# A change to a kernel

A Trainium2 kernel in Tile for eight cores. Each change is traced through the code before it is run; then its result is given, and at the end why.

## The inputs

From the reference program:

~~~python
D_MODEL = 1024
BATCH = 1
SEQ = 512
DEPTH = 2
CHUNK = 64
N_MIXERS = 2
N_CONV_LAYERS = (DEPTH + 1) // 2
N_SSD_LAYERS = DEPTH // 2
N_MOD = 6
EPS = 1e-6
SC_WIDTH = 3
M_EXPAND = 2
M_D_INNER = M_EXPAND * D_MODEL
M_HEAD_DIM = 64
M_N_HEADS = M_D_INNER // M_HEAD_DIM
M_N_GROUPS = 8
M_HEADS_PER_GROUP = M_N_HEADS // M_N_GROUPS
M_D_STATE = 128
M_CONV_WIDTH = 4
M_CONV_DIM = M_D_INNER + 2 * M_N_GROUPS * M_D_STATE
M_IN_DIM = M_D_INNER + M_CONV_DIM + M_N_HEADS
SSD_CHUNK = CHUNK
D_FF = -(-8 * D_MODEL // (3 * 256)) * 256
kernel_name = "hybrid_shortconv_ssd_streaming_trunk"
_drawn_inputs = setup_float32
def setup_float32(seed: int = 0) -> dict:
    key = jax.random.key(0)
    ks = jax.random.split(key, 20)
    f32 = jnp.float32
    nrm = lambda k, shape, scale: jax.random.normal(k, shape, f32) * scale
    dt_init = jnp.exp(jax.random.uniform(ks[11], (N_SSD_LAYERS, M_N_HEADS), f32,
                                         np.log(1e-3), np.log(1e-1)))
    return {
        "x": nrm(ks[0], (BATCH, SEQ, D_MODEL), 1.0),
        "c": nrm(ks[1], (BATCH, D_MODEL), 1.0),
        "ada_w": nrm(ks[2], (D_MODEL, DEPTH * N_MOD * D_MODEL), 0.5 * D_MODEL ** -0.5),
        "ada_b": nrm(ks[3], (DEPTH * N_MOD * D_MODEL,), 0.02),
        "norm_g": 1.0 + nrm(ks[4], (DEPTH, 4, D_MODEL), 0.02),
        "a_w_in": nrm(ks[5], (N_CONV_LAYERS, D_MODEL, 3 * D_MODEL), D_MODEL ** -0.5),
        "a_conv_w": nrm(ks[6], (N_CONV_LAYERS, SC_WIDTH, D_MODEL), SC_WIDTH ** -0.5),
        "a_w_out": nrm(ks[7], (N_CONV_LAYERS, D_MODEL, D_MODEL), D_MODEL ** -0.5),
        "m_w_in": nrm(ks[8], (N_SSD_LAYERS, D_MODEL, M_IN_DIM), D_MODEL ** -0.5),
        "m_conv_w": nrm(ks[9], (N_SSD_LAYERS, M_CONV_WIDTH, M_CONV_DIM), M_CONV_WIDTH ** -0.5),
        "m_conv_b": nrm(ks[10], (N_SSD_LAYERS, M_CONV_DIM), 0.02),
        "m_dt_bias": dt_init + jnp.log(-jnp.expm1(-dt_init)),
        "m_a_log": jnp.log(jax.random.uniform(ks[12], (N_SSD_LAYERS, M_N_HEADS), f32, 1.0, 16.0)),
        "m_d": 1.0 + nrm(ks[13], (N_SSD_LAYERS, M_N_HEADS), 0.1),
        "m_norm_g": 1.0 + nrm(ks[14], (N_SSD_LAYERS, M_D_INNER), 0.02),
        "m_w_out": nrm(ks[15], (N_SSD_LAYERS, M_D_INNER, D_MODEL), M_D_INNER ** -0.5),
        "f_w_in": nrm(ks[16], (DEPTH, D_MODEL, 2 * D_FF), D_MODEL ** -0.5),
        "f_w_out": nrm(ks[17], (DEPTH, D_FF, D_MODEL), D_FF ** -0.5),
    }
def setup_float32(seed=0):
    import zlib
    import numpy as np
    out = dict(_drawn_inputs(seed))
    spreads = {}
    factors = {'norm_g': 2.715, 'm_conv_b': 8.0, 'm_d': 28.264, 'm_norm_g': 42.831}
    for name, (base, spread) in spreads.items():
        noise = np.random.default_rng([zlib.crc32(name.encode()), seed]).standard_normal(out[name].shape)
        drawn = base * np.exp(spread * noise) if base else spread * noise
        out[name] = __import__('jax').numpy.asarray(drawn.astype(out[name].dtype))
    for name, factor in factors.items():
        out[name] = (out[name] * factor).astype(out[name].dtype)
    return out
def setup_inputs():
    return {k: jnp.asarray(v).astype(jnp.bfloat16) for k, v in setup_float32(0).items()}
~~~

## The kernel

This version passes the check below.

~~~python
from concourse import mybir, bass
F32 = mybir.dt.float32
BF = mybir.dt.bfloat16
I32 = mybir.dt.int32
ALU = mybir.AluOpType
ACTF = mybir.ActivationFunctionType
AX = mybir.AxisListType
G8 = [list(range(8))]
ET = mybir.EngineType
CORES = ("core_a", "core_b", "hbm")
P = 128
T = 512
NPC = 2
PT = T // NPC
ST = PT // 8
CH = 128
NCH = PT // CH
FF = 352
EPS = 1e-6
def input_shard_spec():
    return {
        "c": (None, CORES),
        "ada_w": (CORES, None),
        "a_conv_w": (None, None, CORES),
        "a_w_out": (None, CORES, None),
        "m_dt_bias": (None, CORES),
        "m_a_log": (None, CORES),
        "m_d": (None, CORES),
        "m_norm_g": (None, CORES),
        "m_w_out": (None, CORES, None),
        "f_w_out": (None, CORES, None),
    }
def kernel(tc, ins, outs):
    from contextlib import ExitStack
    nc = tc.nc
    out = outs[0]
    V, A, PE, PL, SP = nc.vector, nc.scalar, nc.tensor, nc.gpsimd, nc.sync
    with ExitStack() as es:
        es.enter_context(nc.allow_low_precision("bf16 matmul operands"))
        es.enter_context(nc.allow_non_contiguous_dma("small vectors"))
        const = es.enter_context(tc.tile_pool(name="const", bufs=1))
        wp = es.enter_context(tc.tile_pool(name="w", bufs=1))
        big = es.enter_context(tc.tile_pool(name="big", bufs=1))
        wk = es.enter_context(tc.tile_pool(name="wk", bufs=1))
        pmm = es.enter_context(tc.tile_pool(name="pmm", bufs=6, space=bass.MemoryType.PSUM))
        pch = es.enter_context(tc.tile_pool(name="pch", bufs=1, space=bass.MemoryType.PSUM))
        def mm_bank(dt=F32):
            n = 512 if dt == F32 else 1024
            return pmm.tile([P, n], dt, name="mm")
        cvec = const.tile([P, 1], BF, name="cvec")
        v1 = const.tile([96, P], BF, name="v1")
        v2 = const.tile([96, P], BF, name="v2")
        with tc.manual_schedule(engines={ET.Activation}):
            A.dma_start(out=cvec[:], in_=ins["c"][0, :].rearrange("(p o) -> p o", o=1))
            A.preload_act_table_set("natural_log_exp_and_others")
            A.dma_start(out=v1[:], in_=ins["ada_b"][:].rearrange("(j q) -> j q", q=P))
            A.dma_start(out=v2[0:64, :], in_=ins["norm_g"][:, :, :].rearrange("i n (f q) -> (i n f) q", q=P))
            A.dma_start(out=v2[64:67, :], in_=ins["a_conv_w"][0, :, :])
        pid = SP.partition_id()
        queue = []
        depth = [4]
        mixing = [False]
        def load(out, in_):
            i = SP.dma_start(out=out, in_=in_)
            if len(queue) >= depth[0]:
                tc.add_manual_dep(i.ins, queue[-depth[0]].ins.name,
                                  mybir.DependencyInfo(mybir.DependencyClass.Sync, mybir.DependencyReason.DATA),
                                  reason="short load queue")
            queue.append(i)
            if mixing[0]:
                issue_small()
        smalls = []
        def small(out, in_):
            smalls.append((out, in_))
        def issue_small():
            if smalls:
                o, i = smalls.pop(0)
                SP.dma_start(out=o, in_=i)
        for k in range(2):
            small(v2[67 + 4 * k:71 + 4 * k, :],
                         ins["m_conv_w"][0, :, bass.ds(pid * 256 + k * P, P)])
        for k in range(2):
            small(v2[75 + 4 * k:79 + 4 * k, :],
                         ins["m_conv_w"][0, :, bass.ds(pid * P + 2048 + 1024 * k, P)])
        small(v2[83:85, :], ins["m_norm_g"][0, :].rearrange("(j q) -> j q", q=P))
        cb0 = const.tile([1, 4, P], BF, name="cb0")
        small(cb0[0:1, 0:2, :],
                     ins["m_conv_b"][0:1, bass.ds(pid * 256, 256)].rearrange("o (j q) -> o j q", q=P))
        for k in range(2):
            small(cb0[0:1, 2 + k, :], ins["m_conv_b"][0:1, bass.ds(pid * P + 2048 + 1024 * k, P)])
        dtb = const.tile([P, 4], BF, name="dtb")
        small(dtb[:], ins["m_dt_bias"][0:1, :].to_broadcast([P, 4]))
        alog = const.tile([P, 4], BF, name="alog")
        small(alog[:], ins["m_a_log"][0:1, :].to_broadcast([P, 4]))
        dsk = const.tile([P, 2], BF, name="dsk")
        dv = ins["m_d"][0, :].rearrange("(b h) -> h b", h=2)
        for h in range(2):
            small(dsk[64 * h:64 * h + 64, :], dv[h:h + 1, :].to_broadcast([64, 2]))
        ada = wp.tile([P, 96, P], BF, name="ada", tag="sh1")
        adav = ins["ada_w"][:, :].rearrange("p (j q) -> p j q", q=P)
        def load_ada(lo, hi):
            for j in range(lo, hi, 8):
                load(ada[:, j:j + 8, :], adav[:, j:j + 8, :])
        xboth = wp.tile([P, 8, 1024], BF, name="xboth", tag="sh0")
        xin = xboth[:, 0:4, :]
        xn = xboth[:, 4:8, :]
        xv = ins["x"][0, :, :].rearrange("(k p) d -> p k d", p=P)
        load(xin[:, 0, :], xv[:, 0, :])
        load_ada(0, 8)
        load(xin[:, 1, :], xv[:, 1, :])
        load_ada(8, 16)
        load(xin[:, 2, :], xv[:, 2, :])
        load(xin[:, 3, :], xv[:, 3, :])
        wa = wp.tile([P, 8, 3, P], BF, name="wa")
        for b in (1, 2, 0):
            for kh in range(2):
                load(wa[:, 4 * kh:4 * kh + 4, b, :],
                             ins["a_w_in"][0, 512 * kh:512 * kh + 512, bass.ds(pid * P + b * 1024, P)].rearrange("(k p) q -> p k q", p=P))
        load_ada(16, 48)
        wao = wp.tile([P, 8, P], BF, name="wao")
        load(wao[:], ins["a_w_out"][0, :, :].rearrange("p (f q) -> p f q", q=P))
        xo = const.tile([ST * NPC, 1024], BF, name="xo")
        for q in range(NPC):
            load(xo[q * ST:(q + 1) * ST, :], ins["x"][0, bass.ds(pid * ST + q * PT, ST), :])
        load_ada(48, 96)
        wfi, wfo = [], []
        def load_ffn(i):
            w = wp.tile([P, 8, 2, FF], BF, name=f"wfi{i}")
            for kh in range(2):
                for b in range(2):
                    load(w[:, 4 * kh:4 * kh + 4, b, :],
                                 ins["f_w_in"][i, 512 * kh:512 * kh + 512, bass.ds(pid * FF + b * 2816, FF)].rearrange("(k p) q -> p k q", p=P))
            wo = wp.tile([P, 3, 1024], BF, name=f"wfo{i}")
            for k in range(2):
                load(wo[:, k, :], ins["f_w_out"][i, k * P:(k + 1) * P, :])
            load(wo[0:96, 2, :], ins["f_w_out"][i, 256:352, :])
            wfi.append(w)
            wfo.append(wo)
        mixing[0] = True
        load_ffn(0)
        depth[0] = 3
        wm = wp.tile([P, 8, 772], BF, name="wm")
        def wmcol(lo, n, off):
            for kh in range(2):
                load(wm[:, 4 * kh:4 * kh + 4, lo:lo + n],
                             ins["m_w_in"][0, 512 * kh:512 * kh + 512, bass.ds(off, n)].rearrange("(k p) q -> p k q", p=P))
        wmcol(512, 128, pid * 128 + 4096)
        wmcol(640, 128, pid * 128 + 5120)
        wmcol(768, 4, pid * 4 + 6144)
        wmcol(256, 256, pid * 256 + 2048)
        wmcol(0, 256, pid * 256)
        wmo = wp.tile([P, 2, 1024], BF, name="wmo")
        for k in range(2):
            load(wmo[:, k, :], ins["m_w_out"][0, k * P:(k + 1) * P, :])
        load_ffn(1)
        while smalls:
            issue_small()
        ident = const.tile([P, P], BF, name="ident")
        PL.memset(ident[:], 0.0)
        PL.affine_select(out=ident[:], in_=ident[:], compare_op=ALU.not_equal, fill=1.0, base=0,
                         pattern=[[-1, P]], channel_multiplier=1)
        ident8 = const.tile([P, P], BF, name="ident8")
        V.tensor_scalar(out=ident8[:], in0=ident[:], scalar1=0.125, scalar2=None, op0=ALU.mult)
        onesm = const.tile([P, P], BF, name="onesm")
        V.memset(onesm[:], 1.0 / 1024.0)
        onesf = const.tile([P, P], F32, name="onesf")
        V.memset(onesf[:], 1.0)
        onesr = const.tile([1, PT], BF, name="onesr")
        V.memset(onesr[:], 1.0)
        epsc = const.tile([P, 1], F32, name="epsc")
        V.memset(epsc[:], EPS)
        trif = const.tile([P, P], F32, name="trif")
        trib = const.tile([P, P], BF, name="trib")
        neg = const.tile([P, 4, P], BF, name="neg")
        def ssd_consts():
            PL.affine_select(out=trif[:], in_=onesf[:], compare_op=ALU.is_ge, fill=0.0, base=0,
                             pattern=[[1, P]], channel_multiplier=-1)
            PL.memset(neg[:], 0.0)
            for h in range(4):
                PL.affine_select(out=neg[:, h, :], in_=neg[:, h, :], compare_op=ALU.is_ge, fill=-1e30, base=0,
                                 pattern=[[1, P]], channel_multiplier=-1)
            V.tensor_copy(trib[:], trif[:])
        def rsqrt(dst, ms, tmp):
            A.activation(out=tmp, in_=ms, func=ACTF.Ln, bias=epsc[:])
            A.activation(out=dst, in_=tmp, func=ACTF.Exp, scale=-0.5)
        def sigmoid(t, src):
            A.activation(out=t, in_=src, func=ACTF.Exp, scale=-1.0)
            A.activation(out=t, in_=t, func=ACTF.Ln, bias=1.0)
            A.activation(out=t, in_=t, func=ACTF.Exp, scale=-1.0)
        csg = const.tile([P, 1], F32, name="csg")
        with tc.high_priority():
            sigmoid(csg[:], cvec[:])
        sc = const.tile([P, 1], BF, name="sc")
        PL.tensor_tensor(out=sc[:], in0=csg[:], in1=cvec[:], op=ALU.mult)
        vt = const.tile([P, 192], F32, name="vt")
        modt = const.tile([P, 96], F32, name="modt")
        allps = {}
        def mod_send(lo, hi):
            n = hi - lo
            pm = mm_bank()
            PE.matmul(pm[:, 0:n], lhsT=v1[:], rhs=ident8[0:96, lo:hi], start=True, stop=False)
            for j in range(lo, hi):
                PE.matmul(pm[:, j - lo:j - lo + 1], lhsT=ada[:, j, :], rhs=sc[:], start=False, stop=j == hi - 1)
            part = const.tile([P, n], F32, name=f"part{lo}")
            V.tensor_copy(part[:], pm[:, 0:n])
            allp = const.tile([P, 8, n], F32, name=f"allp{lo}")
            with tc.collective(replica_groups=G8, shared_outs=[allp[:]], sems=1, stream=f"m{lo}") as cc:
                inc = cc.remote_dma_broadcast_einops(allp[:], part[:], remote_sem=cc.sems[0], repeat="R p f -> S p R f")
                cc.wait_inc(cc.sems[0], inc, acquire=[allp[:]])
            allps[lo] = allp
        def mod_fin(lo, hi):
            allp = allps[lo]
            V.tensor_reduce(out=modt[:, lo:hi], in_=allp[:].rearrange("p r j -> p j r"), axis=AX.X, op=ALU.add)
        def mod_part(lo, hi):
            mod_send(lo, hi)
            mod_fin(lo, hi)
        def vec_transpose():
            pv = mm_bank(BF)
            PE.transpose(pv[:, 0:67], v2[0:67, :], ident[0:67, 0:67])
            V.tensor_copy(vt[:, 96:163], pv[:, 0:67])
        Sv = const.tile([P, 4, 8], F32, name="Sv")
        Gv = const.tile([P, 4, 8], F32, name="Gv")
        def modj(L, k):
            return modt[:, (L * 3 + k) * 8:(L * 3 + k + 1) * 8]
        def ng(L, post):
            o = 96 + ((L // 2) * 4 + (L % 2) * 2 + post) * 8
            return vt[:, o:o + 8]
        def mod_pre(L):
            V.scalar_tensor_tensor(out=Sv[:, L, :], in0=modj(L, 1), scalar=1.0, in1=ng(L, 0), op0=ALU.add, op1=ALU.mult)
        def mod_post(L):
            V.tensor_tensor(out=Gv[:, L, :], in0=modj(L, 2), in1=ng(L, 1), op=ALU.mult)
        hfull = [big.tile([P, 8, 8, ST], BF, name=f"h{q}") for q in range(NPC)]
        xr = [big.tile([P, 8, ST], F32, name=f"xr{q}") for q in range(NPC)]
        dga = const.tile([P, 3, P], BF, name="dga")
        ssq = const.tile([P, 4], F32, name="ssq")
        rst = const.tile([P, 4], F32, name="rst")
        rlt = const.tile([P, 4], F32, name="rlt")
        def xhat(k):
            V.tensor_scalar(out=xn[:, k, :], in0=xin[:, k, :], scalar1=rst[:, k:k + 1], scalar2=None, op0=ALU.mult)
        def flip(q):
            for fh in range(2):
                pt = mm_bank(BF)
                for i in range(4):
                    f = 4 * fh + i
                    for kk in range(2):
                        PE.transpose(pt[:, i * 256 + kk * P:i * 256 + (kk + 1) * P], xn[:, 2 * q + kk, f * P:(f + 1) * P], ident[:])
                pts[q, fh] = pt
        def first_h(q):
            for i in range(4):
                for fh in range(2):
                    f = 4 * fh + i
                    o = hin[q][fh][:, i, :]
                    s = pts[q, fh][:, i * 256:(i + 1) * 256]
                    if fh:
                        A.activation(out=o, in_=s, func=ACTF.Identity, scale=Sv[:, 0, f:f + 1], bias=modt[:, f:f + 1])
                    else:
                        V.tensor_scalar(out=o, in0=s, scalar1=Sv[:, 0, f:f + 1], scalar2=modt[:, f:f + 1],
                                        op0=ALU.mult, op1=ALU.add)
        def sqa(k):
            A.activation(out=xn[:, k, :], in_=xin[:, k, :], func=ACTF.Square, scale=1.0 / 32.0, accum_out=ssq[:, k:k + 1])
        pts = {}
        hin = [[wk.tile([P, 4, PT], BF, name=f"hi{q}{fh}", tag=f"hi{q}" if fh else f"sE{q}") for fh in range(2)] for q in range(NPC)]
        with tc.manual_schedule(engines={ET.Activation, ET.DVE, ET.PE}):
            sqa(0)
            V.scalar_tensor_tensor(out=xn[:, 1, :], in0=xin[:, 1, :], scalar=1.0 / 1024.0, in1=xin[:, 1, :],
                                   op0=ALU.mult, op1=ALU.mult, accum_out=ssq[:, 1:2])
            mod_send(0, 16)
            vec_transpose()
            rsqrt(rst[:, 0:2], ssq[:, 0:2], rlt[:, 0:2])
            sqa(2)
            sqa(3)
            xhat(0)
            xhat(1)
            flip(0)
            for k in range(3):
                V.tensor_scalar(out=dga[:, k, :], in0=ident[:], scalar1=vt[:, 160 + k:161 + k], scalar2=None, op0=ALU.mult)
            mod_fin(0, 16)
            mod_pre(0)
            first_h(0)
            rsqrt(rst[:, 2:4], ssq[:, 2:4], rlt[:, 2:4])
            xhat(2)
            xhat(3)
        def own_rows():
            pt = mm_bank(BF)
            for f in range(8):
                PE.transpose(pt[:, f * 64:(f + 1) * 64], xo[:, f * P:(f + 1) * P], ident[0:64, 0:64])
            for q in range(NPC):
                V.tensor_copy(xr[q][:], pt[:, 0:512].rearrange("p (f t) -> p f t", t=64)[:, :, q * ST:(q + 1) * ST])
        def y_partial(q, blocks):
            ys = wk.tile([P, 8, 8, ST], BF, name=f"ys{q}", tag=f"ys{q}")
            nb = len(blocks)
            pbs = {}
            passes = [range(nb)] if nb < 3 else [range(nb - 1), range(nb - 1, nb)]
            for ps in passes:
                for fp in range(4):
                    if fp not in pbs:
                        pbs[fp] = mm_bank()
                    for i in range(2):
                        f = fp * 2 + i
                        for n in ps:
                            w, rhs = blocks[n]
                            PE.matmul(pbs[fp][:, i * PT:(i + 1) * PT], lhsT=w(f), rhs=rhs,
                                      start=n == 0 and i == 0, stop=n == nb - 1 and i == 1)
                    if ps[-1] == nb - 1:
                        o = ys[:, :, 2 * fp:2 * fp + 2, :].rearrange("p r f t -> p f r t")
                        i_ = pbs[fp][:].rearrange("p (f r t) -> p f r t", f=2, t=ST)
                        if fp % 2:
                            V.tensor_copy(o, i_)
                        else:
                            A.copy(o, i_)
                    if not (fp == 3 and ps[-1] == nb - 1):
                        yield 0.27 * len(ps), 0.0
            return ys
        def a2a(q, ys):
            ya = wk.tile([P, 8, 8, ST], BF, name=f"ya{q}")
            with tc.collective(replica_groups=G8, shared_outs=[ya[:]], sems=1, stream=f"q{q}") as cc:
                inc = cc.remote_dma_broadcast_einops(
                    ya[:].rearrange("p r f t -> p r (f t)"), ys[:].rearrange("p r f t -> p r (f t)"),
                    remote_sem=cc.sems[0], rearrange="R p S e -> S p R e")
                cc.wait_inc(cc.sems[0], inc, acquire=[ya[:]])
            return ya
        def ag(q, hs):
            with tc.collective(replica_groups=G8, shared_outs=[hfull[q][:]], sems=1, stream=f"q{q}") as cc:
                inc = cc.remote_dma_broadcast_einops(
                    hfull[q][:].rearrange("p r f t -> p r (f t)"), hs[:].rearrange("p f t -> p (f t)"),
                    remote_sem=cc.sems[0], repeat="R p e -> S p R e")
                cc.wait_inc(cc.sems[0], inc, acquire=[hfull[q][:]])
        def bcf(ap):
            return ap.unsqueeze(2).to_broadcast([P, 8, ST])
        def bct(ap):
            return ap.unsqueeze(1).to_broadcast([P, 8, ST])
        def chain_body(L, q, ya):
            py = pch.tile([P, 512], F32, name=f"py{q}")
            pyv = py[:, 0:PT].rearrange("p (f t) -> p f t", t=ST)
            for s in range(8):
                PE.matmul(py[:, 0:PT], lhsT=ident[:], rhs=ya[:, s, :, :].rearrange("p f t -> p (f t)"),
                          start=s == 0, stop=s == 7)
            sq = wk.tile([P, 8, ST], BF, name=f"csq{q}")
            A.activation(out=sq[:], in_=pyv, func=ACTF.Square)
            gy = wk.tile([P, 8, ST], F32, name=f"cgy{q}")
            V.tensor_tensor(out=gy[:], in0=pyv, in1=bcf(Gv[:, L, :]), op=ALU.mult)
            yield 1.05, 0.7
            ms = py[:, PT:PT + ST]
            for f in range(8):
                PE.matmul(ms, lhsT=onesm[:], rhs=sq[:, f, :], start=f == 0, stop=f == 7)
            rl = wk.tile([P, ST], F32, name=f"crl{q}")
            rs = wk.tile([P, ST], F32, name=f"crs{q}")
            rsqrt(rs[:], ms, rl[:])
            t1 = wk.tile([P, 8, ST], F32, name=f"ct1{q}")
            V.tensor_tensor(out=t1[:], in0=gy[:], in1=bct(rs[:]), op=ALU.mult)
            if L == 3:
                xb = wk.tile([P, 8, ST], BF, name=f"cxb{q}")
                V.tensor_tensor(out=xb[:], in0=t1[:], in1=xr[q][:], op=ALU.add)
                yield 0.3, 1.8
                pt = mm_bank(BF)
                for f in range(8):
                    PE.transpose(pt[0:ST, f * P:(f + 1) * P], xb[:, f, :], ident[:])
                osd = wk.tile([ST, 1024], BF, name=f"os{q}")
                V.tensor_copy(osd[:, 0:512], pt[0:ST, 0:512])
                A.copy(osd[:, 512:1024], pt[0:ST, 512:1024])
                orc = wp.tile([ST, 8, 1024], BF, name=f"orc{q}", tag=f"sh{q}")
                with tc.collective(replica_groups=G8, shared_outs=[orc[:]], sems=1, stream=f"q{q}") as cc:
                    inc = cc.remote_dma_broadcast_einops(orc[:], osd[:], remote_sem=cc.sems[0], repeat="R p e -> S p R e")
                    cc.wait_inc(cc.sems[0], inc, acquire=[orc[:]])
                SP.dma_start(out=out[0, q * PT:(q + 1) * PT, :].rearrange("(r t) d -> t r d", t=ST), in_=orc[:])
                yield 0.9, 0.0
                return
            V.tensor_tensor(out=xr[q][:], in0=t1[:], in1=xr[q][:], op=ALU.add)
            sq2 = wk.tile([P, 8, ST], BF, name=f"csq{q}")
            A.activation(out=sq2[:], in_=xr[q][:], func=ACTF.Square)
            xs = wk.tile([P, 8, ST], F32, name=f"cgy{q}")
            V.tensor_tensor(out=xs[:], in0=xr[q][:], in1=bcf(Sv[:, L + 1, :]), op=ALU.mult)
            yield 0.3, 2.5
            ms2 = py[:, PT + ST:PT + 2 * ST]
            for f in range(8):
                PE.matmul(ms2, lhsT=onesm[:], rhs=sq2[:, f, :], start=f == 0, stop=f == 7)
            rl2 = wk.tile([P, ST], F32, name=f"crl{q}")
            rs2 = wk.tile([P, ST], F32, name=f"crs{q}")
            rsqrt(rs2[:], ms2, rl2[:])
            h1 = wk.tile([P, 8, ST], F32, name=f"ct1{q}")
            V.tensor_tensor(out=h1[:], in0=xs[:], in1=bct(rs2[:]), op=ALU.mult)
            hs = wk.tile([P, 8, ST], BF, name=f"hs{q}")
            V.tensor_tensor(out=hs[:], in0=h1[:], in1=bcf(modj(L + 1, 0)), op=ALU.add)
            ag(q, hs)
            yield 0.3, 4.5, 2 + L + q / 2
        def chain(L, q, ya):
            g = chain_body(L, q, ya)
            while True:
                with tc.high_priority():
                    try:
                        r = next(g)
                    except StopIteration:
                        return
                yield r
        def proj(dst, q, w):
            for k in range(8):
                PE.matmul(dst, lhsT=w(k), rhs=hfull[q][:, :, k, :], start=k == 0, stop=k == 7)
        def proj0(dst, q, w):
            order = (0, 4, 1, 5, 2, 6, 3, 7)
            for n, k in enumerate(order):
                PE.matmul(dst, lhsT=w(k), rhs=hin[q][k // 4][:, k % 4, :], start=n == 0, stop=n == 7)
        cv = big.tile([P, 2 + T], BF, name="cv")
        V.memset(cv[:, 0:2], 0.0)
        def conv_mixer(q):
            p1, p2 = mm_bank(), mm_bank()
            proj0(p1[:, 0:PT], q, lambda k: wa[:, k, 1, :])
            yield 1.05, 0.0
            csb = wk.tile([P, PT], BF, name=f"csb{q}")
            A.copy(csb[:], p1[:, 0:PT])
            proj0(p2[:, 0:PT], q, lambda k: wa[:, k, 2, :])
            V.tensor_tensor(out=cv[:, 2 + q * PT:2 + (q + 1) * PT], in0=p2[:, 0:PT], in1=csb[:], op=ALU.mult)
            yield 2.1, 0.0
            p3 = mm_bank()
            proj0(p3[:, 0:PT], q, lambda k: wa[:, k, 0, :])
            bsb = wk.tile([P, PT], BF, name=f"bsb{q}")
            A.copy(bsb[:], p3[:, 0:PT])
            yield 1.05, 0.0
            p4 = mm_bank()
            for k in range(3):
                PE.matmul(p4[:, 0:PT], lhsT=dga[:, k, :], rhs=cv[:, q * PT + k:q * PT + k + PT], start=k == 0, stop=k == 2)
            bu = wk.tile([P, PT], BF, name=f"bu{q}")
            V.tensor_tensor(out=bu[:], in0=p4[:, 0:PT], in1=bsb[:], op=ALU.mult)
            yield 0.4, 0.6
            return [(lambda f: wao[:, f, :], bu[:])]
        def ffn(i, q):
            gu = wk.tile([P, 3, PT], BF, name=f"gu{q}")
            for m in range(3):
                n = 128 if m < 2 else 96
                pb = mm_bank()
                proj(pb[0:n, 0:PT], q, lambda k: wfi[i][:, k, 0, m * P:m * P + n])
                yield 1.05, 0.0
                proj(pb[0:n, PT:2 * PT], q, lambda k: wfi[i][:, k, 1, m * P:m * P + n])
                th = wk.tile([P, PT], F32, name="fth", bufs=2)
                sigmoid(th[0:n, :], pb[0:n, 0:PT])
                sg = wk.tile([P, PT], F32, name="fsg", bufs=2)
                V.tensor_tensor(out=sg[0:n, :], in0=th[0:n, :], in1=pb[0:n, 0:PT], op=ALU.mult)
                V.tensor_tensor(out=gu[0:n, m, :], in0=sg[0:n, :], in1=pb[0:n, PT:2 * PT], op=ALU.mult)
                yield 1.05, 0.0 if m < 2 else 0.8
            blocks = []
            for m in range(3):
                n = 128 if m < 2 else 96
                blocks.append((lambda f, m=m, n=n: wfo[i][0:n, m, f * P:(f + 1) * P], gu[0:n, m, :]))
            return blocks
        vm = const.tile([P, 18], F32, name="vm")
        dgm = const.tile([P, 4, 4, P], BF, name="dgm")
        dgd = const.tile([P, 2, P], BF, name="dgd")
        na = const.tile([P, 4], F32, name="na")
        dskf = const.tile([P, 2], F32, name="dskf")
        pre = big.tile([P, 4, 4 + T], BF, name="pre")
        xbc = big.tile([P, 4, T], BF, name="xbc")
        state = big.tile([P, 4, 64], F32, name="state")
        stateb = big.tile([P, 4, 64], BF, name="stateb")
        def ssd_setup():
            pv = mm_bank(BF)
            PE.transpose(pv[:, 0:85], v2[0:85, :], ident[0:85, 0:85])
            V.tensor_copy(vm[:], pv[:, 67:85])
            for b in range(4):
                for k in range(4):
                    V.tensor_scalar(out=dgm[:, b, k, :], in0=ident[:], scalar1=vm[:, 4 * b + k:4 * b + k + 1],
                                    scalar2=None, op0=ALU.mult)
            V.tensor_copy(dskf[:], dsk[:])
            for b in range(2):
                V.tensor_scalar(out=dgd[:, b, :], in0=ident[:], scalar1=dskf[:, b:b + 1], scalar2=None, op0=ALU.mult)
            A.activation(out=na[:], in_=alog[:], func=ACTF.Exp)
            V.tensor_scalar(out=na[:], in0=na[:], scalar1=-1.0, scalar2=None, op0=ALU.mult)
            V.memset(pre[:, :, 0:3], 0.0)
        def ssd(q):
            t0 = q * PT
            n = 4 * NCH
            def wt(name, shape, dt=F32):
                return wk.tile(shape, dt, name=f"{name}{q}")
            hc = wk.tile([P, 8, PT], BF, name="hc", tag=f"ys{q}")
            for r in range(NCH):
                V.tensor_copy(hc[:, :, r * CH:(r + 1) * CH].rearrange("p f (r t) -> p f r t", t=ST),
                              hfull[q][:, 4 * r:4 * r + 4, :, :].rearrange("p r f t -> p f r t"))
            def pair(b2):
                pb = mm_bank()
                for i in range(2):
                    b = 2 * b2 + i
                    proj(pb[:, i * PT:(i + 1) * PT], q, lambda k: wm[:, k, 256 + b * P:256 + (b + 1) * P])
                for i in range(2):
                    o = pre[:, 2 * b2 + i, 3 + t0:3 + t0 + PT]
                    (A.copy if i else V.tensor_copy)(o, pb[:, i * PT:(i + 1) * PT])
            pair(1)
            yield 2.1, 0.0
            pd = mm_bank()
            for c in range(NCH):
                for k in range(8):
                    PE.matmul(pd[:, 4 * c:4 * c + 4], lhsT=hc[:, k, c * CH:(c + 1) * CH], rhs=wm[:, k, 768:772], start=k == 0, stop=k == 7)
            dx = wt("sdx", [P, NCH, 4])
            V.tensor_tensor(out=dx[:], in0=pd[:, 0:n].rearrange("p (c h) -> p c h", h=4),
                            in1=dtb[:].unsqueeze(1).to_broadcast([P, NCH, 4]), op=ALU.add)
            ab = wt("sab", [P, NCH, 4])
            V.scalar_tensor_tensor(out=ab[:], in0=dx[:], scalar=-1.0, in1=dx[:], op0=ALU.mult, op1=ALU.max)
            A.activation(out=ab[:], in_=ab[:], func=ACTF.Exp, scale=-1.0)
            A.activation(out=ab[:], in_=ab[:], func=ACTF.Ln, bias=1.0)
            dt = wt("sdt", [P, NCH, 4])
            V.scalar_tensor_tensor(out=dt[:], in0=dx[:], scalar=1e-30, in1=ab[:], op0=ALU.max, op1=ALU.add)
            ldt = wt("sldt", [P, n])
            A.activation(out=ldt[:], in_=dt[:].rearrange("p c h -> p (c h)"), func=ACTF.Ln)
            da = wt("sda", [P, NCH, 4])
            V.tensor_tensor(out=da[:], in0=dt[:], in1=na[:].unsqueeze(1).to_broadcast([P, NCH, 4]), op=ALU.mult)
            dah = wt("sdah", [P, NCH, 4], BF)
            V.tensor_copy(dah[:], da[:])
            dal = wt("sdal", [P, NCH, 4], BF)
            V.tensor_tensor(out=dal[:], in0=da[:], in1=dah[:], op=ALU.subtract)
            yield 0.5, 0.0
            pair(0)
            yield 2.1, 0.0
            pc = mm_bank()
            PE.matmul(pc[:, 0:n], lhsT=trif[:], rhs=da[:].rearrange("p c h -> p (c h)"), start=True, stop=True)
            PE.matmul(pc[:, n:2 * n], lhsT=onesf[:], rhs=da[:].rearrange("p c h -> p (c h)"), start=True, stop=True)
            ecd = wt("secd", [P, 2, NCH, 4])
            A.activation(out=ecd[:].rearrange("p a c h -> p (a c h)"), in_=pc[:, 0:2 * n], func=ACTF.Exp)
            bE = wt("sbE", [P, n])
            V.tensor_tensor(out=bE[:], in0=ldt[:], in1=pc[:, 0:n], op=ALU.subtract)
            dte = wt("sdte", [P, n])
            V.tensor_tensor(out=dte[:], in0=pc[:, n:2 * n], in1=bE[:], op=ALU.add)
            wst = wt("swst", [P, NCH, 4])
            A.activation(out=wst[:].rearrange("p c h -> p (c h)"), in_=dte[:], func=ACTF.Exp)
            def conv(b2):
                pb = mm_bank()
                for i in range(2):
                    b = 2 * b2 + i
                    for k in range(4):
                        PE.matmul(pb[:, i * PT:(i + 1) * PT], lhsT=dgm[:, b, k, :], rhs=pre[:, b, t0 + k:t0 + k + PT],
                                  start=k == 0, stop=False)
                    PE.matmul(pb[:, i * PT:(i + 1) * PT], lhsT=cb0[:, b, :], rhs=onesr[:], start=False, stop=True)
                th = wk.tile([P, 2 * PT], F32, name="sth", bufs=2)
                sigmoid(th[:], pb[:])
                V.tensor_tensor(out=xbc[:, 2 * b2:2 * b2 + 2, t0:t0 + PT],
                                in0=th[:].rearrange("p (b t) -> p b t", b=2),
                                in1=pb[:].rearrange("p (b t) -> p b t", b=2), op=ALU.mult)
            conv(1)
            yield 1.5, 0.0
            conv(0)
            yield 1.3, 0.0
            E = wk.tile([P, NCH, 4, P], BF, name=f"sE{q}", tag=f"sE{q}")
            for c in range(NCH):
                pcs = mm_bank()
                for h in range(4):
                    o = pcs[:, h * P:(h + 1) * P]
                    PE.matmul(o, lhsT=dah[:, c, h:h + 1].to_broadcast([P, P]), rhs=trib[:], start=h == 0, stop=False)
                    PE.matmul(o, lhsT=dal[:, c, h:h + 1].to_broadcast([P, P]), rhs=trib[:], start=False, stop=h == 3)
                PE.matmul(pcs[:], lhsT=ident[:], rhs=neg[:].rearrange("p h l -> p (h l)"), start=False, stop=True,
                          skip_group_check=True)
                for h in range(4):
                    A.activation(out=E[:, c, h, :], in_=pcs[:, h * P:(h + 1) * P], func=ACTF.Exp, bias=bE[:, 4 * c + h:4 * c + h + 1])
                yield 0.8, 0.0
            pz = mm_bank()
            for c in range(NCH):
                for k in range(8):
                    PE.matmul(pz[:, c * PT:(c + 1) * PT], lhsT=hc[:, k, c * CH:(c + 1) * CH], rhs=wm[:, k, 0:256],
                              start=k == 0, stop=k == 7)
            zth = wk.tile([P, 2 * PT], F32, name="sth", bufs=2)
            sigmoid(zth[:], pz[:])
            sz = wt("ssz", [P, NCH, PT], BF)
            V.tensor_tensor(out=sz[:].rearrange("p c e -> p (c e)"), in0=zth[:], in1=pz[:], op=ALU.mult)
            yield 2.1, 0.0
            xt, xw, bt, M = [], [], [], []
            for c in range(NCH):
                tc0 = t0 + c * CH
                Bm, Cm = xbc[:, 2, tc0:tc0 + CH], xbc[:, 3, tc0:tc0 + CH]
                pcb = mm_bank()
                PE.matmul(pcb[:, 0:P], lhsT=Bm, rhs=Cm, start=True, stop=True)
                cbs = wt(f"scb{c}", [P, P], BF)
                A.copy(cbs[:], pcb[:, 0:P])
                ptx = mm_bank(BF)
                for b in range(3):
                    PE.transpose(ptx[:, b * P:(b + 1) * P], xbc[:, b, tc0:tc0 + CH], ident[:])
                xb_ = wt(f"sxb{c}", [P, 3 * P], BF)
                A.copy(xb_[:], ptx[:, 0:384])
                xt.append(xb_[:, 0:256].rearrange("p (h e) -> p h e", h=4))
                bt.append(xb_[:, 256:384])
                m_ = wt(f"sM{c}", [P, 4, P], BF)
                V.tensor_tensor(out=m_[:], in0=E[:, c], in1=cbs[:].unsqueeze(1).to_broadcast([P, 4, P]), op=ALU.mult)
                M.append(m_)
                w_ = wt(f"sxw{c}", [P, 4, 64], BF)
                V.tensor_tensor(out=w_[:], in0=ptx[:, 0:256].rearrange("p (h e) -> p h e", h=4),
                                in1=wst[:, c, :].unsqueeze(2).to_broadcast([P, 4, 64]), op=ALU.mult)
                xw.append(w_)
                yield 0.4, 0.4
            ss = wt("sss", [P, NCH])
            yz = wt("syz", [P, NCH, 256], BF)
            for c in range(NCH):
                tc0 = t0 + c * CH
                first = q == 0 and c == 0
                last = q == NPC - 1 and c == NCH - 1
                Y = mm_bank()
                for b in range(2):
                    PE.matmul(Y[:, b * P:(b + 1) * P], lhsT=xbc[:, b, tc0:tc0 + CH], rhs=dgd[:, b, :], start=b == 0, stop=b == 1)
                for h in range(4):
                    PE.matmul(Y[:, h * 64:(h + 1) * 64], lhsT=M[c][:, h, :], rhs=xt[c][:, h, :], start=False,
                              stop=first and h == 3, skip_group_check=True)
                if not first:
                    PE.matmul(Y[:, 256:512], lhsT=xbc[:, 3, tc0:tc0 + CH], rhs=stateb[:].rearrange("p h e -> p (h e)"),
                              start=False, stop=True, skip_group_check=True)
                if not last:
                    pss = mm_bank()
                    PE.matmul(pss[:, 0:256], lhsT=bt[c], rhs=xw[c][:].rearrange("p h e -> p (h e)"), start=True, stop=True)
                    psv = pss[:, 0:256].rearrange("p (h e) -> p h e", h=4)
                    if first:
                        V.tensor_copy(state[:], psv)
                    else:
                        V.tensor_tensor(out=state[:], in0=state[:], in1=ecd[:, 1, c, :].unsqueeze(2).to_broadcast([P, 4, 64]), op=ALU.mult)
                        V.tensor_tensor(out=state[:], in0=state[:], in1=psv, op=ALU.add)
                    PL.tensor_copy(stateb[:], state[:])
                if first:
                    V.tensor_tensor(out=yz[:, c, :], in0=Y[:, 0:256], in1=sz[:, c, :], op=ALU.mult)
                else:
                    y1 = wk.tile([P, 256], F32, name="sy1")
                    y2 = wk.tile([P, 256], BF, name="sy2")
                    V.tensor_tensor(out=y1[:].rearrange("p (h e) -> p h e", h=4), in0=Y[:, 256:512].rearrange("p (h e) -> p h e", h=4),
                                    in1=ecd[:, 0, c, :].unsqueeze(2).to_broadcast([P, 4, 64]), op=ALU.mult)
                    V.tensor_tensor(out=y2[:], in0=y1[:], in1=Y[:, 0:256], op=ALU.add)
                    V.tensor_tensor(out=yz[:, c, :], in0=y2[:], in1=sz[:, c, :], op=ALU.mult)
                jk = wk.tile([P, 256], BF, name="sjk")
                A.activation(out=jk[:], in_=yz[:, c, :], func=ACTF.Square, scale=1.0 / 16.0, accum_out=ss[:, c:c + 1])
                yield 1.0, 1.0
            rl = wt("srl", [P, NCH])
            rg = wt("srg", [P, NCH])
            pn = mm_bank(BF)
            yt = wt("syt", [P, NCH, 256], BF)
            for c in range(NCH):
                rsqrt(rg[:, c:c + 1], ss[:, c:c + 1], rl[:, c:c + 1])
                V.tensor_scalar(out=yt[:, c, :], in0=yz[:, c, :], scalar1=rg[:, c:c + 1], scalar2=None, op0=ALU.mult)
                for b in range(2):
                    PE.transpose(pn[:, b * PT + c * CH:b * PT + (c + 1) * CH], yt[:, c, b * P:(b + 1) * P], ident[:])
            yn = wt("syn", [P, 2, PT], BF)
            A.activation(out=yn[:, 0, :], in_=pn[:, 0:PT], func=ACTF.Copy, scale=vm[:, 16:17])
            V.tensor_scalar(out=yn[:, 1, :], in0=pn[:, PT:2 * PT], scalar1=vm[:, 17:18], scalar2=None, op0=ALU.mult)
            yield 0.4, 0.6
            return [(lambda f, b=b: wmo[:, b, f * P:(f + 1) * P], yn[:, b, :]) for b in range(2)]
        DEPTH4 = 4
        done = set()
        def stream(q):
            for L in range(DEPTH4):
                while q and (L, q - 1) not in done:
                    yield None
                blocks = yield from (conv_mixer(q) if L == 0 else ssd(q) if L == 2 else ffn(L // 2, q))
                done.add((L, q))
                ys = yield from y_partial(q, blocks)
                ya = a2a(q, ys)
                yield (0.54 if L == 2 else 0.27), 3.5, 0.1 + L / 10
                while ("mod", L) not in done:
                    yield None
                yield from chain(L, q, ya)
        def extras():
            own_rows()
            yield 0.5, 0.0
            mod_send(16, 48)
            yield 0.9, 3.5
            mod_fin(16, 48)
            mod_post(0), mod_pre(1), mod_post(1)
            done.update([("mod", 0), ("mod", 1)])
            yield 0.0, 14.0
            mod_send(48, 96)
            yield 1.3, 5.0
            mod_fin(48, 96)
            mod_pre(2), mod_post(2), mod_pre(3), mod_post(3)
            done.update([("mod", 2), ("mod", 3)])
            yield 0.0, 8.0
            ssd_consts()
            ssd_setup()
            yield 0.2, 0.0
        def second_h():
            flip(1)
            first_h(1)
            yield 1.0, 0.0
        live = [[9.0, 1, stream(0)], [14.5, 1.5, stream(1)], [14.0, 0, extras()], [11.0, 0, second_h()]]
        now = 9.0
        with tc.manual_schedule(engines={ET.PE, ET.Pool, ET.DVE, ET.Activation}):
            while live:
                blocked = set()
                while True:
                    c = [s for s in live if id(s) not in blocked]
                    assert c, "trunk order"
                    first = min(max(s[0], now) for s in c)
                    s = min((s for s in c if max(s[0], now) <= first + 0.3), key=lambda s: s[1])
                    try:
                        r = next(s[2])
                    except StopIteration:
                        live.remove(s)
                        break
                    if r is None:
                        blocked.add(id(s))
                        continue
                    now = max(now, s[0]) + r[0]
                    s[0] = now + r[1]
                    if len(r) > 2:
                        s[1] = r[2]
                    break
~~~

## The check

Each version is built for the chip and then run in the instruction-level simulator with its race detector on. The run must end, and the outputs must be finite and agree with the reference within bounds. A version can fail by a data race, a semaphore race, a deadlock, NaN or inf, wrong values, a read of memory that it has not written, or a refusal by the build. The simulator fills memory that was never written with NaN and refuses most reads of bytes that still belong to an earlier tile. Tile gives a tile its slot at its first write; tiles of one tag take their slots in the order in which the code first writes them, while other ready work may be reordered; a deadlock over slots is found when the kernel is built.

## Change 1, to the kernel above

~~~diff
--- before.py
+++ after.py
@@ -122,7 +122,6 @@
         xo = const.tile([ST * NPC, 1024], BF, name="xo")
         for q in range(NPC):
             load(xo[q * ST:(q + 1) * ST, :], ins["x"][0, bass.ds(pid * ST + q * PT, ST), :])
-        load_ada(48, 96)
         wfi, wfo = [], []
         def load_ffn(i):
             w = wp.tile([P, 8, 2, FF], BF, name=f"wfi{i}")
@@ -136,9 +135,10 @@
             load(wo[0:96, 2, :], ins["f_w_out"][i, 256:352, :])
             wfi.append(w)
             wfo.append(wo)
+        load_ffn(0)
         mixing[0] = True
-        load_ffn(0)
-        depth[0] = 3
+        depth[0] = 2
+        load_ada(48, 96)
         wm = wp.tile([P, 8, 772], BF, name="wm")
         def wmcol(lo, n, off):
             for kh in range(2):
@@ -149,6 +149,7 @@
         wmcol(768, 4, pid * 4 + 6144)
         wmcol(256, 256, pid * 256 + 2048)
         wmcol(0, 256, pid * 256)
+        depth[0] = 1
         wmo = wp.tile([P, 2, 1024], BF, name="wmo")
         for k in range(2):
             load(wmo[:, k, :], ins["m_w_out"][0, k * P:(k + 1) * P, :])
@@ -454,10 +455,12 @@
             pv = mm_bank(BF)
             PE.transpose(pv[:, 0:85], v2[0:85, :], ident[0:85, 0:85])
             V.tensor_copy(vm[:], pv[:, 67:85])
+            yield 0.1, 1.5
             for b in range(4):
                 for k in range(4):
                     V.tensor_scalar(out=dgm[:, b, k, :], in0=ident[:], scalar1=vm[:, 4 * b + k:4 * b + k + 1],
                                     scalar2=None, op0=ALU.mult)
+                yield 0.0, 1.5
             V.tensor_copy(dskf[:], dsk[:])
             for b in range(2):
                 V.tensor_scalar(out=dgd[:, b, :], in0=ident[:], scalar1=dskf[:, b:b + 1], scalar2=None, op0=ALU.mult)
@@ -642,32 +645,31 @@
                 ys = yield from y_partial(q, blocks)
                 ya = a2a(q, ys)
                 yield (0.54 if L == 2 else 0.27), 3.5, 0.1 + L / 10
-                while ("mod", L) not in done:
+                while ("mod", min(L + 1, 3)) not in done:
                     yield None
                 yield from chain(L, q, ya)
         def extras():
+            mod_send(16, 48)
+            yield 0.9, 0.0
             own_rows()
-            yield 0.5, 0.0
-            mod_send(16, 48)
-            yield 0.9, 3.5
+            yield 0.5, 3.5
             mod_fin(16, 48)
             mod_post(0), mod_pre(1), mod_post(1)
             done.update([("mod", 0), ("mod", 1)])
-            yield 0.0, 14.0
+            yield 0.0, 13.0
             mod_send(48, 96)
-            yield 1.3, 5.0
+            yield 1.3, 2.0
+            ssd_consts()
+            yield from ssd_setup()
             mod_fin(48, 96)
             mod_pre(2), mod_post(2), mod_pre(3), mod_post(3)
             done.update([("mod", 2), ("mod", 3)])
-            yield 0.0, 8.0
-            ssd_consts()
-            ssd_setup()
-            yield 0.2, 0.0
+            yield 0.0, 0.0
         def second_h():
             flip(1)
             first_h(1)
             yield 1.0, 0.0
-        live = [[9.0, 1, stream(0)], [14.5, 1.5, stream(1)], [14.0, 0, extras()], [11.0, 0, second_h()]]
+        live = [[9.0, 1, stream(0)], [14.5, 1.5, stream(1)], [14.0, 1.2, extras()], [11.0, 0, second_h()]]
         now = 9.0
         with tc.manual_schedule(engines={ET.PE, ET.Pool, ET.DVE, ET.Activation}):
             while live:
~~~

### Trace

1. Hunks in order.
 - `load_ada(48, 96)` leaves its place before the FFN loads. It is six loads into `ada[:, 48:96, :]` (tag `sh1`).
 - `load_ffn(0)` (seven loads) now runs before `mixing[0] = True`, at depth 4. Depth then becomes 2 and `load_ada(48, 96)` follows.
 - `depth[0] = 1` is set before the `wmo` loads.
 - `ssd_setup` becomes a generator with yields after `vm` and after each `b` of `dgm`.
 - The stream waits on `("mod", min(L + 1, 3))` instead of `("mod", L)`.
 - `extras` sends 16..48 before `own_rows`. It runs `ssd_consts` and `yield from ssd_setup()` before `mod_fin(48, 96)`, with new delays.
 - The priority of `extras` goes from 0 to 1.2.
 - No shape, tag, pool or collective name changes.

2. Load queue. Are all writes still issued, with legal dependencies? `load` adds an edge to `queue[-depth[0]]` when the queue is long enough. At depth 2 the edge goes to the load before the previous one, and at depth 1 to the previous one, `queue[-1]`, taken before the append. Every edge points backwards, so the edges form no cycle. They are Sync edges on full DMA completion, and a shorter depth only adds waiting. The x, `wa`, `wao` and `xo` loads keep their relative order. None of the load targets shares a slot with an earlier tile: `sh0` and `sh1` are reused only by `orc0` and `orc1` at the end. So no load waits on compute, and none can hold another for ever.

3. Small loads. `smalls` holds 2+2+1+1+2+1+1+2 = 12 entries. With mixing set after `load_ffn(0)`, six go out with `ada` 48..96, and six more with the first `wm` loads (ten loads in all). Nothing is left for `while smalls`, which is harmless. All twelve are traced before `ssd_setup` and `ssd` read `v2[67:85]`, `cb0`, `dtb`, `alog` and `dsk`. `vec_transpose` reads `v2[0:67]`, which the Activation queue writes, and that part is untouched.

4. FFN lists. `wfi` and `wfo` are appended in the order `load_ffn(0)`, `load_ffn(1)`, so indices 0 and 1 still name the right weights. `ffn(L // 2, q)` gives 0 for L=1 and 1 for L=3. Closed.

5. Generator conversion. Is `ssd_setup` consumed fully? Its only call is `yield from ssd_setup()`. A bare call would have traced nothing and left `vm` and `dgm` unwritten; here every part is driven. Steps: transpose and `vm`, yield; four groups of four `dgm` writes, each followed by a yield; then `dskf`, `dgd`, `na` and the memset of `pre[:, :, 0:3]` run in the resume after the last yield. The yielded pairs have two values, so `len(r) > 2` is false and the priority stays 1.2.

6. Can a stream reach `ssd` before setup ends? Stream 0 at L=1 must pass `("mod", min(2, 3))`, that is `("mod", 2)`, before `chain(1, 0, ...)`, and only after that chain comes L=2. `done.update([("mod", 2), ("mod", 3)])` stands after `yield from ssd_setup()` and `mod_fin(48, 96)`. So `trif`, `trib`, `neg`, `vm`, `dgm`, `dgd`, `na` and the `pre` head are traced before the first `ssd` line. Stream 1 passes the same test.

7. Modulation reads.
 - L=0 waits for `("mod", 1)`, which the first `done.update` adds together with `("mod", 0)`. Its chain reads `Gv[:, 0]`, `Sv[:, 1]` and `modj(1, 0)` = `modt[:, 24:32]`, and `mod_fin(16, 48)` covers those.
 - L=1 waits for 2 and reads `Gv[:, 1]`, `Sv[:, 2]`, `modt[:, 48:56]`, covered by `mod_fin(48, 96)`.
 - L=2 reads `Gv[:, 2]`, `Sv[:, 3]` and `modt[:, 72:80]`.
 - L=3 waits for 3 and reads only `Gv[:, 3]`.
 The new key therefore covers the L+1 operands, which the old key did not cover by itself.

8. `own_rows` after `mod_send(16, 48)`. `xr` is read first by chain L=0 (`in1=xr[q][:]`), after `("mod", 1)`. Order in `extras`: send, yield, `own_rows`, yield, fin, update. So `xr` is written first. `mod_send` needs `v1`, `ident8`, `sc` and `ada[16:48]`, all traced earlier.

9. The scheduler loop. Can the assertion `trunk order` fire? It needs every live generator to yield None. `extras` and `second_h` never yield None, so until `extras` ends some entry is runnable. After it ends all four mod keys are in `done`. Stream 0's other wait is guarded by `while q and`, so it is always runnable; stream 1 waits for `(L, 0)`, which stream 0 adds. When stream 0 ends, all four are present. Closed.

10. `hin[1]` before its use: `second_h` has time 11.0 and priority 0, and stream 1 starts at 14.5. At any pick where 14.5 is within 0.3 of `first`, `second_h` has also become eligible and its priority is the lowest initial one. Stream 0's lowered priorities (0.1) come only after its a2a, are still above 0, and touch a different generator. So `flip(1)` and `first_h(1)` are traced first.

11. PSUM slots, six `mm` banks. Does the altered interleaving make PE wait for a bank whose reader comes later in the order? Long holders: `y_partial` with three blocks keeps four banks across yields; `ffn` `pb` and `conv_mixer` `p1` each keep one across a yield. `mod_send` takes one bank and copies it out in the same step, `own_rows` one, `ssd_setup`'s `pv` one, read before its first yield. During stream 0's L=1 `y_partial` four are held; `extras` adds one at a time, five in all. If stream 1 is inside `conv_mixer`, `p1` then `p2` make six, and `p2` is read in its step.

12. Two `y_partial` holders would need eight. Priority after a chain is `2 + L + q / 2`: 2.0 for stream 0 and 2.5 for stream 1 at L=1, 4.0 and 4.5 at L=3. Stream 1 cannot enter `ffn` until `done.add((L, 0))`, which stream 0 follows straight into `y_partial`, whose yields carry delay 0.0. At equal time 2.0 beats 2.5, so stream 0 finishes its four banks first. `extras` at 1.2 can step between, releasing its bank in the step. While stream 0 then waits for `("mod", 2)`, its banks have already been copied into `ys`. No cycle found.

13. Cross-core and engine cycles. The `m48` collective now has traced DVE, Pool and PE work between send and `mod_fin`. That work depends on `v2`, `alog` and `dsk` loads and constants, none on `m48` or a remote core. PE may stall at `mod_send(48, 96)` for the later `ada` loads, but those depend only on earlier SP loads. Every core traces the same order, and in it each collective's send comes before its `wait_inc` and the readers, so no core waits for a send that sits behind its own wait. The collectives of the streams `m16`, `m48`, `q0`, `q1` keep `sems=1` each.

14. Weighing. No fault was met. The riskiest new access is the read of the late setup tiles and of `modt[:, 48:]` by chain L=1 and `ssd`; `while ("mod", min(L + 1, 3)) not in done` together with the placement of `done.update` after `ssd_setup` and `mod_fin(48, 96)` closes it. What remains open is bank pressure under the new interleaving, which the counts put at no more than six. The forecast is a pass.

Verdict before the run: it passes the check (chance of passing: 90 in 100).

### Result

The version passed the check.

## Why change 1 passed

A near version read memory that it had not written, or went out of bounds:

~~~text
concourse.bass_interp.WorkerFailure: Worker process crashed during simulation: 1 (exit code 1), 2 (exit code 1), 3 (exit code 1), 4 (exit code 1), 5 (exit code 1), 6 (exit code 1), 7 (exit code 1), 8 (exit code 1)
Worker 1 raised RuntimeError: Attempt to read data for sbuf tensor Sv_229 (id: 37) accessed memory that's uninitialized
(The other workers' errors are in this exception's `raised`, and on stderr.)
~~~

From that version to this one:

~~~diff
--- before.py
+++ after.py
@@ -646,5 +646,5 @@
                 ya = a2a(q, ys)
                 yield (0.54 if L == 2 else 0.27), 3.5, 0.1 + L / 10
-                while ("mod", L) not in done:
+                while ("mod", min(L + 1, 3)) not in done:
                     yield None
                 yield from chain(L, q, ya)
@@ -658,8 +658,8 @@
             done.update([("mod", 0), ("mod", 1)])
             yield 0.0, 13.0
+            mod_send(48, 96)
+            yield 1.3, 2.0
             ssd_consts()
             yield from ssd_setup()
-            mod_send(48, 96)
-            yield 1.3, 6.0
             mod_fin(48, 96)
             mod_pre(2), mod_post(2), mod_pre(3), mod_post(3)
~~~

The easiest place to break was the read of modulation operands in `chain_body`. At layer L below 3 it reads `Sv[:, L + 1, :]` and `modj(L + 1, 0)`, one layer ahead of `Gv[:, L, :]`. Tile derives dependencies from the order in which code is traced, so a read traced before its write finds the bytes as they were before that write, here bytes nothing has written. That is a property of the printed generator loop together with the check's rule on unwritten memory.

Change 1 puts `mod_pre(2)` behind `ssd_consts()` and `ssd_setup` with its five yields; it already stood after `mod_fin(48, 96)`. Under the key `("mod", L)`, stream 0 at L=1 would be released by the first `done.update`, which adds only mods 0 and 1, and could read `Sv[:, 2, :]` before `mod_pre(2)` is traced. The new line `while ("mod", min(L + 1, 3)) not in done` holds it for mod 2, added after `mod_pre(2)`.

The near version kept the old key and had the send after the setup. Its message names `Sv_229` as uninitialized, which is the chain L=1 read: the message does not name the instruction, but every other read of `Sv` (column 0 in `first_h`, column 1 at L=0, column 3 at L=2) is traced after its `mod_pre`, even under the old key. Of the two differences the new key is the one that guards the read whatever the delays; moving the send alone gives no such guard. The kernel before the change also had the old key; there only the scheduler's delays and priority 0 for `extras` placed `mod_pre(2)` first.

On a chip. No chip run of this version is shown, and a pass in the simulator leaves that open.

The trace in hindsight. Step 7 decided it: L=1 "waits for 2 and reads" `Sv[:, 2]`, and "the old key did not cover by itself" that operand, which is what the near run showed.

One slip: step 7 lists `Gv[:, 1]` among the operands covered by `mod_fin(48, 96)`. It is written by `mod_post(1)` from `modt[:, 40:48]`, which `mod_fin(16, 48)` fills; the guard is passed after both, so the conclusion stands. Steps 9, 10 and 12 follow from the loop's pick rule and hold. The bank tally of step 11 was not traced through `now`.

Recounted: 12 smalls, six `ada` loads and ten `wm` loads are right. The pass settles the bank doubt of steps 11 and 12 for the simulator's build.

To carry over. When a change delays or splits the producer in a generator-driven trace order, list every operand each consumer reads, including those indexed L+1, and check that the guard it waits on is set after all their writes.
